# A change to a kernel

A Trainium2 kernel in raw Bass. Each change is traced through the code before it is run; then its result is given, and at the end why.

## The inputs

From the reference program:

~~~python
D_MODEL = 2048
BATCH = 1
SEQ = 512
DEPTH = 1
HEAD_DIM = 64
D_RWKV = 1024
D_FOX = D_MODEL - D_RWKV
H_RWKV = D_RWKV // HEAD_DIM
H_FOX = D_FOX // HEAD_DIM
D_DECAY_LORA = 64
D_AAA_LORA = 64
D_GATE_LORA = 160
D_FF = 4 * D_MODEL
D_PLE = 256
Q_BLOCK = 128
NORM_EPS = 1e-6
GN_EPS = 64e-5
N_SHIFT = 3 * D_RWKV + D_DECAY_LORA + D_AAA_LORA + D_GATE_LORA
D_IN = N_SHIFT + 3 * D_FOX + H_FOX
RWKV_SPLITS = [D_RWKV, 2 * D_RWKV, 3 * D_RWKV, 3 * D_RWKV + D_DECAY_LORA, 3 * D_RWKV + D_DECAY_LORA + D_AAA_LORA]
FOX_SPLITS = [D_FOX, 2 * D_FOX, 3 * D_FOX]
kernel_name = "hybrid_rwkv7_fox_parallel_heads"
_drawn_inputs = setup_inputs
def setup_inputs(seed: int = 0) -> dict:
    key = jax.random.key(seed)
    ks = jax.random.split(key, 32)
    f32 = jnp.float32
    def nrm(k, shape, scale):
        return jax.random.normal(k, shape, f32) * scale
    L = DEPTH
    return {
        "x": nrm(ks[0], (BATCH, SEQ, D_MODEL), 1.0),
        "p": nrm(ks[1], (DEPTH, BATCH, SEQ, D_PLE), 1.0),
        "norm_mix": 1.0 + nrm(ks[2], (L, D_MODEL), 0.02),
        "w_in": nrm(ks[3], (L, D_MODEL, D_IN), D_MODEL ** -0.5),
        "mu_shift": 0.5 + nrm(ks[4], (L, N_SHIFT), 0.1),
        "w0": nrm(ks[5], (L, D_RWKV), 0.5),
        "w2": nrm(ks[6], (L, D_DECAY_LORA, D_RWKV), D_DECAY_LORA ** -0.5),
        "a0": nrm(ks[7], (L, D_RWKV), 0.1),
        "a2": nrm(ks[8], (L, D_AAA_LORA, D_RWKV), D_AAA_LORA ** -0.5),
        "g2": nrm(ks[9], (L, D_GATE_LORA, D_RWKV), D_GATE_LORA ** -0.5),
        "k_k": 0.85 + nrm(ks[10], (L, D_RWKV), 0.02),
        "k_a": 1.0 + nrm(ks[11], (L, D_RWKV), 0.02),
        "r_k": nrm(ks[12], (L, H_RWKV, HEAD_DIM), 0.1),
        "gn_w": 1.0 + nrm(ks[13], (L, D_RWKV), 0.02),
        "gn_b": nrm(ks[14], (L, D_RWKV), 0.02),
        "b_f": 3.0 + nrm(ks[15], (L, H_FOX), 1.0),
        "q_norm": 1.0 + nrm(ks[16], (L, HEAD_DIM), 0.02),
        "k_norm": 1.0 + nrm(ks[17], (L, HEAD_DIM), 0.02),
        "w_out": nrm(ks[18], (L, D_MODEL, D_MODEL), D_MODEL ** -0.5),
        "norm_mlp": 1.0 + nrm(ks[19], (L, D_MODEL), 0.02),
        "w_ff1": nrm(ks[20], (L, D_MODEL, D_FF), D_MODEL ** -0.5),
        "w_ff2": nrm(ks[21], (L, D_FF, D_MODEL), D_FF ** -0.5),
        "norm_ple": 1.0 + nrm(ks[22], (L, D_MODEL), 0.02),
        "w_ple_gate": nrm(ks[23], (L, D_MODEL, D_MODEL), D_MODEL ** -0.5),
        "w_ple_proj": nrm(ks[24], (L, D_PLE, D_MODEL), D_PLE ** -0.5),
        "norm_final": 1.0 + nrm(ks[25], (D_MODEL,), 0.02),
    }
def setup_inputs(seed=0):
    import zlib
    import numpy as np
    out = dict(_drawn_inputs(seed))
    spreads = {}
    factors = {'norm_mix': 3.358,
     'a0': 2.994,
     'k_k': 200.0,
     'k_a': 5.58,
     'gn_w': 58.112,
     'gn_b': 62.768,
     'q_norm': 32.492,
     'k_norm': 37.654,
     'norm_mlp': 11.604,
     'norm_ple': 200.0,
     'norm_final': 20.369,
     'p': 8.0,
     'w_ple_gate': 8.0,
     'w_ple_proj': 8.0}
    for name, (base, spread) in spreads.items():
        noise = np.random.default_rng([zlib.crc32(name.encode()), seed]).standard_normal(out[name].shape)
        drawn = base * np.exp(spread * noise) if base else spread * noise
        out[name] = __import__('jax').numpy.asarray(drawn.astype(out[name].dtype))
    for name, factor in factors.items():
        out[name] = (out[name] * factor).astype(out[name].dtype)
    return out
~~~

## The kernel

This version passes the check below. Parts that the changes do not touch are left out, as marked.

~~~python
import numpy as np
from contextlib import ExitStack
import concourse.bass as bass
from concourse import mybir
F32 = mybir.dt.float32
F32R = mybir.dt.float32r
ALU = mybir.AluOpType
ACT = mybir.ActivationFunctionType
AX = mybir.AxisListType
P = 128
D = 2048
T = 512
KT = D // P
HD = 64
DR = 1024
NPAIR = DR // P
# ... lines 17 to 19 left out
C = 64
# ... lines 21 to 26 left out
Z_TILES = 50
Z_PAIR = 6
Z_COLUMNS = (DR, N_SHIFT, N_SHIFT + DR, N_SHIFT + 2 * DR, 0, 2 * DR)
Z_LEAD = 3
DECAY = float(np.exp(-0.5))
C_ID, C_ONE, C_MASK, C_LVT, C_LVL = 0, 128, 256, 384, 448
C_BLK, C_HEAD, C_CAUS = 832, 960, 974
# ... lines 34 to 68 left out
def build(nc, x, p, norm_mix, w_in, mu_shift, w0, w2, a0, a2, g2, k_k, k_a, r_k, gn_w, gn_b, b_f, q_norm,
# ... lines 70 to 72 left out
    def sg(name):
        if name not in sems:
            sems[name] = ctx.enter_context(nc.semaphore(name))
        return sems[name]
# ... lines 77 to 107 left out
    def const(c, n, parts=slice(0, P)):
        return cst[parts, c:c + n]
    ident, ones, eye2 = const(C_ID, P), const(C_ONE, P), const(C_EYE2, C)
    acc = [nc.alloc_psum_tensor(f"acc{i}", [P, T], F32) for i in range(2)]
    bank = [nc.alloc_psum_tensor(f"bank{i}", [P, T], F32) for i in range(6)]
# ... lines 113 to 140 left out
    at = [arena]
# ... lines 142 to 146 left out
    at = [arena]
# ... lines 148 to 156 left out
    vs = sb("vs", [P, T], at)
# ... lines 158 to 164 left out
    t2 = sb("t2", [P, T], at)
    ab = sb("ab", [P, NC, 4, C], at)
    bon = sb("bon", [P, T], at)
# ... lines 168 to 173 left out
    vtm = sb("vtm", [P, T // P, P], at)
# ... lines 175 to 179 left out
    og = sb("og", [P, T], at)
# ... lines 181 to 184 left out
    at = [once_at]
# ... lines 186 to 194 left out
    at = [(nc.sbuf_base + 63) // 64 * 64]
# ... lines 196 to 203 left out
    nm = sb("nm", [P, 5, NPAIR, C], at)
    xx = sb("xx", [P, 4, NPAIR, C], at)
    xf = sb("xf", [P, NPAIR, C], at)
    qt = sb("qt", [P, NPAIR, C], at)
# ... lines 208 to 211 left out
    at = [arena]
# ... lines 213 to 220 left out
    H = NPAIR // 2
    pairs = [slice(g * H, (g + 1) * H) for g in range(2)]
    p_b, x_b, t_b, w_b = bank[0:2], bank[2:4], acc, bank[4:6]
    heads = (slice(0, HD), slice(HD, P))
    def m3(b, n=NPAIR):
        return b.rearrange("p (n t) -> p n t", n=n)
    def low(b):
        return m3(b[:, 0:H * C], H)
# ... lines 229 to 237 left out
    at = [arena]
    spread4 = sb("spread4", [P, 4, P], at)
    assert at[0] <= after_state
    at = [after_y]
# ... lines 242 to 248 left out
    at = [(nc.sbuf_base + 63) // 64 * 64]
# ... lines 250 to 263 left out
    M_OUT = Z_TILES
    M_FF = M_OUT + KT
    M_GATE = M_FF + FG * 2 * KT
    logit_banks = [[bank[2][:, 0:P], bank[2][:, P:3 * P], bank[3][:, 0:3 * P], bank[4][:, :]],
                   [bank[1][:, 0:P], bank[0][:, 0:2 * P], bank[1][:, P:], bank[5][:, :]]]
# ... lines 269 to 275 stand in the diff
        def _(sp):
            def unit(slot, src, n):
                sp.wait_ge(sg("w_split"), n + 1)
                sp.dma_start(w_raw[:, slot, :, :], src).then_inc(sg(f"w_landed{slot}"), 16)
            def stream(view, row, column, m, tiles, outer=0):
                with sp.Fori(0, tiles // 2) as i:
# ... lines 282 to 286 left out
            sp.wait_ge(sg("cleared"), 1)
# ... lines 288 to 298 left out
            for f in range(KT):
# ... lines 300 to 307 left out
                if f >= 3:
                    for dst, src in others[(f - 3) * 2:(f - 2) * 2]:
                        sp.dma_start(dst, src).then_inc(sg("parameters_landed"), 16)
            for s in range(2):
                unit(s, w_in_v[:, s * UK:(s + 1) * UK, 3 * DR + P:3 * DR + 2 * P], Z_ODD + 2 + s)
            def pair_units(i, m, t):
                for s in range(2):
                    sp.wait_ge(sg("w_split"), i * (2 * Z_PAIR) + (Z_ODD + 2 * m + s + 1))
                    sp.sem_inc(sg("waits_taken"), 1)
                    sp.dma_start(w_raw[:, s, :, :], w_in_v[:, s * UK:(s + 1) * UK, bass.ds(i * P + (Z_COLUMNS[t] + (m - 2) // Z_PAIR * P), P)]).then_inc(
                        sg(f"w_landed{s}"), 16)
            def load_pair(i):
                sp.wait_ge(sg("side_inputs_used"), i + 1)
                sp.sem_inc(sg("waits_taken"), 1)
# ... lines 322 to 324 left out
                for k in range(2):
                    sp.dma_start(ncb[:, k, :], c_d[bass.ds(i * 2 + k, 1), :].broadcast_to([P, T])).then_inc(sg("side_landed"), 16)
# ... lines 327 to 332 left out
            for dst, src in ((xin_wa[:, 1:], z_d[0]), (xin_g[:, 1:], z_d[1]), (xin_h[:, 1:], zo_d[0:32, :]),
# ... lines 334 to 336 left out
                sp.dma_start(dst, src).then_inc(sg("once_landed"), 16)
# ... lines 338 to 343 left out
            for t in range(Z_LEAD):
                pair_units(NPAIR - 1, 2 + Z_LEAD + t, Z_LEAD + t)
# ... lines 346 to 350 left out
            sp.wait_ge(sg("unit_done"), 2 + Z_ODD + 2 * Z_TILES)
            def load_early(m):
                sp.dma_start(x_t[:, :, :, :], ab_d[:, m, 0:4:2, :, :]).then_inc(sg("early_landed"), 16)
            def load_chunk(c):
                sp.dma_start(x_c[:, :, :, :], ab_d[:, c, :, :, :]).then_inc(sg("chunk_landed"), 16)
                sp.dma_start(v_c[:, :, :], v_d[c]).then_inc(sg("chunk_landed"), 16)
            def load_r(c):
# ... lines 358 to 363 stand in the diff
            sp.wait_ge(sg("bonus_taken"), i + 1)
            sp.dma_start(v_d[:, :, i, :].rearrange("c p t -> p c t"), vs[:, :].rearrange("p (c t) -> p c t", c=NC)).then_inc(sg("features_stored"), 16)
            sp.dma_start(bonus_d[i, :, :], bon[:, :]).then_inc(sg("features_stored"), 16)
            sp.wait_ge(sg("fox_taken"), i + 2)
            sp.dma_start(fox_d[i, :, :], og[:, :]).then_inc(sg("fox_stored"), 16)
# ... lines 369 to 376 stand in the diff
            sp.dma_start(g2a[:, :], g2[0, 0:P, :]).then_inc(sg("output_landed"), 16)
            sp.dma_start(g2b[:, :], g2[0, P:P + 32, :]).then_inc(sg("output_landed"), 16)
            for k in range(4):
                sp.dma_start(yf[:, 2 * k:2 * k + 2, :], fox_d[2 * k:2 * k + 2, :, :].rearrange("n p t -> p n t")).then_inc(sg("output_landed"), 16)
            sp.wait_ge(sg("begun"), 2)
            load_early(2)
            for c in range(NC - 1):
                sp.wait_ge(sg("turned"), 3 * c + 3)
                load_chunk(c + 1)
                if c < NC - 2:
                    sp.wait_ge(sg("begun"), c + 3)
                    load_early(min(c + 3, NC - 1))
# ... lines 389 to 434 left out
        def _(pe):
            pe.sem_inc(sg("unit_done"), 2 + Z_ODD)
            pe.sem_inc(sg("x_transposed"), 4)
            pe.sem_inc(sg("ple_done"), 2)
            pe.sem_inc(sg("final_transposed"), 4)
            mm = nc.tensor.matmul
            def gemm(dst, hi, lo, n, width=P, ready=None, beside=None):
                for s in range(2):
                    pe.wait_ge(sg("w_split"), n + s + 3)
                    for k in range(UK):
                        kt = s * UK + k
                        if ready is not None and k == 0:
                            pe.wait_ge(sg("operand_split"), ready + (UK if s == 0 else KT))
# ... lines 448 to 455 left out
            def tiles(m, count, hi, lo, ready=None, outer=0, after=None, beside=None):
                with pe.Fori(0, count // 2) as i:
                    for b in range(2):
                        pe.wait_ge(sg("acc_taken"), i * 2 + outer + (m + b + 1))
# ... lines 460 to 462 left out
            def spread_sumsq(n):
                pe.wait_ge(sg("squares_summed"), 2 + KT * (n + 1))
                mm(bank[3][:, :], ones, sumsq[:, :], start=True, stop=True).then_inc(sg("sumsq_spread"), 1)
            pe.wait_ge(sg("first_landed"), 32)
            mm(bank[0][:, 0:16], prow[0:16, 0, :], ident[0:16, 0:16], start=True, stop=True).then_inc(sg("gain_transposed"), 1)
# ... lines 468 to 501 left out
            mm(bank[5][:, :], ones, sumsq[:, :], start=True, stop=True).then_inc(sg("sumsq_spread"), 1)
            tiles(0, 2, a_hi, a_lo)
            def pair_tiles(i, m, beside, count=Z_PAIR):
                for t in range(count):
                    pe.wait_ge(sg("acc_taken"), i * Z_PAIR + (m + t + 1))
                    gemm(acc[(m + t) % 2][:, :], a_hi, a_lo, i * (2 * Z_PAIR) + (Z_ODD + 2 * (m + t)), beside=lambda u: beside(i, 2 * t + u))
            def once(_, at):
                if at == 4:
                    pe.wait_ge(sg("f_cumulated"), 1)
                    for q in range(T // P):
                        last = mm(bank[0][:, q * 16:(q + 1) * 16], f1[:, q * P:(q + 1) * P], ident[0:16, 0:16], start=True, stop=True)
                    last.then_inc(sg("c_transposed"), 1)
            def logits(i):
                pe.wait_ge(sg("qk_ready"), i * 3 + 3)
                pe.wait_ge(sg("fv_ready"), i + 1)
                for q in range(T // P):
                    for k, ph in enumerate(heads):
                        mm(logit_banks[k][q], qh[ph, q * P:(q + 1) * P], kh[ph, 0:(q + 1) * P], start=True, stop=True).then_inc(sg("logits_done"), 1)
            def transpose_probs(i, k, banks=prob_banks):
                pe.wait_ge(sg("probs_ready"), i * 2 + (k + 1))
                for j, dst in enumerate(banks[k]):
# ... lines 523 to 533 stand in the diff
                pe.wait_ge(sg("lora_features_ready"), 1)
                pe.wait_ge(sg("fox_taken"), i + 1)
                mm(bank[0][:, :], wa_in[0:64, :], tx[0:64, :], start=True, stop=True)
                mm(bank[1][:, :], wa_in[64:128, :], tx[64:128, :], start=True, stop=True).then_inc(sg("lora_multiplied"), 1)
            def head_sums(i):
                pe.wait_ge(sg("k_squares_ready"), i + 1)
                pe.wait_ge(sg("qk_squares_ready"), i * 2 + 2)
                for n, src in enumerate((t1[:, :], sq[:, 0, :], sq[:, 1, :])):
                    last = mm(bank[5][32 * n:32 * n + 32, :], const(C_SEL, 32), src, start=True, stop=True)
                last.then_inc(sg("head_sums_done"), 1)
            def spread_rows(i):
                pe.wait_ge(sg("row_split"), i + 1)
                for n in range(3):
                    last = mm(bank[2 + n][:, :], spread_r[:, n, :], row_mix[0:96, :], start=True, stop=True)
                last.then_inc(sg("head_spread"), 1)
            def turn_values(i):
                pe.wait_ge(sg("fv_landed"), i * 16 + 16)
                pe.wait_ge(sg("sigmoids_ready"), i * 2 + 2)
# ... lines 552 to 570 stand in the diff
                last_side(i, at)
                if at == 8:
                    transpose_probs(i, 0)
                if at == 9.5:
                    transpose_probs(i, 1)
                if at == 10:
                    sum_bonus(i)
                if at == 10.5:
                    weigh_values(i)
            pair_tiles(0, 2, once, Z_LEAD)
            with pe.Fori(0, NPAIR - 1) as i:
# ... lines 582 to 588 stand in the diff
                return v if isinstance(v, int) else pe.snap(pe.to_reg(v))
            def settled():
                pe.wait_ge(sg("state_ready"), 1)
            def within(dst, lhs, rhs, a, b, start=True, stop=True):
                for j in range(H):
                    for q in range(2):
                        for g in range(2):
                            i, o = heads[q ^ (g & a)], heads[q ^ (g & b)]
                            last = mm(low(dst[g])[o, j, :], lhs(i, g * H + j), rhs(i, g * H + j),
                                      start=start and (stop or j == 0), stop=stop and (start or j == H - 1))
                return last
            def grown(dst, lhs, rhs, a, b, lv):
                for j in range(H):
                    for q in range(2):
                        for g in range(2):
                            i, o = heads[q ^ (g & a)], heads[q ^ (g & b)]
                            last = mm(low(dst[g])[o, j, :], lhs(i, g * H + j), rhs(i, g * H + j),
                                      start=lv == 1 and j == 0, stop=lv > 1 or j == H - 1, skip_group_check=lv > 1)
                return last
# ... lines 608 to 627 left out
            def begin(m):
                begin_rows()
                begin_turned()
            def begin_rows():
                to_time(w_b, lambda ph, n: x_t[ph, 0, n, :], lambda ph, n: x_t[ph, 1, n, :])
            def begin_turned():
                to_time(w_b, lambda ph, n: x_t[ph, 1, n, :], lambda ph, n: x_t[ph, 0, n, :], at=H * C).then_inc(sg("begun"), 1)
            def gram_of_b(dst):
                to_time(dst, lambda ph, n: x_c[ph, 2, n, :], lambda ph, n: x_c[ph, 1, n, :]).then_inc(sg("b_gram_done"), 1)
            def gram_of_k(n):
# ... lines 638 to 640 left out
                to_time(t_b, lambda ph, n: x_c[ph, 3, n, :], lambda ph, n: x_c[ph, 0:2, n, :], P).then_inc(sg("k_gram_done"), 1)
            def first(n, lv):
                masked, turned = value(5 * n + lv), value(2 * n + 2 if lv == 1 else 8 * n + 2 * (lv - 1))
                settled()
# ... lines 645 to 651 stand in the diff
                settled()
                pe.wait_ge(sg("q_ready"), taken)
                if lv > 1:
                    pe.wait_ge(sg("x_ready"), x_taken)
# ... lines 656 to 665 stand in the diff
                pe.wait_ge(sg("state_ready"), one)
                pe.wait_ge(sg("r2_done"), one)
                to_time(w_b, lambda ph, n: x_c[ph, 0, n, :], lambda ph, n: st[ph, feature(n), :], b=TURNED, start=False).then_inc(sg("r_done"), 1)
            def solve():
                within(w_b, lambda i, m: xf[i, m, :], lambda i, m: rr[i, m, :], TURNED, ROWS).then_inc(sg("sa_done"), 1)
            def output(one):
                for j in range(H):
                    for q in range(2):
                        for ph in heads:
                            last = mm(low(w_b[q])[ph, j, :], st[ph, q * H + j, :], r_c[ph, 2 * j + q, :], start=j == 0, stop=False)
# ... lines 676 to 678 left out
                to_features(w_b, lambda tp, m: tm[tp, 0, m, :], lambda tp, m: gk[tp, m, 1, :])
                to_features(w_b, lambda tp, m: sa[tp, m, :], lambda tp, m: gb[tp, m, :], stop=True).then_inc(sg("y_multiplied"), 1)
            def new_state():
                to_features(w_b, lambda tp, m: tm[tp, 2, m, :], lambda tp, m: tm[tp, 0, m, :], start=True)
                to_features(w_b, lambda tp, m: tm[tp, 1, m, :], lambda tp, m: sa[tp, m, :], stop=True).then_inc(sg("s_done"), 1)
# ... lines 684 to 699 stand in the diff
            with nc.Fori(0, NC - 1, engines=bass.OrderedEngineSet([pe.engine]), hint_back_edge=True, head_slot={pe.engine: 0}) as c:
                n, one, two = c + 1, value(c + 1), value(2 * c + 2)
                first(n, 1)
                pe.wait_ge(sg("state_summed"), two)
                turn(w_b[0], v_c[:, :, :])
                turn(w_b[1], x_c[:, 2, :, :])
# ... lines 706 to 708 left out
                gram_of_b(p_b)
                second(n, 1)
# ... lines 711 to 735 left out
                landed, begun = value(16 * c + 16), value(2 * c + 6)
                settled()
                pe.wait_ge(sg("begun_ready"), begun)
                pe.wait_ge(sg("raw_ready"), begun)
# ... lines 740 to 756 left out
            pe.wait_ge(sg("inverse_ready"), 2 * NC)
# ... lines 758 to 857 left out
        def _(act):
            act.sem_inc(sg("fox_taken"), 1)
# ... lines 860 to 918 left out
            def pair_tiles(i, m, beside, count=Z_PAIR):
                for t in range(count):
                    for s in range(2):
                        hi_unit(s, i, m + t + 1, a_turn=Z_PAIR)
                        beside(i, 2 * t + s + 1)
            def once(_, at):
# ... lines 925 to 943 left out
            def exps(i, k, rows=range(T // P)):
                for q in rows:
                    act.wait_ge(sg("logits_max_ready"), i * 8 + (4 * k + q + 1))
                    w = pr[:, k, q, 0:(q + 1) * P]
                    A(w, w, ACT.Exp, bias=nmx[:, k, q:q + 1], accum_out=rsum[:, k, q:q + 1]).then_inc(sg("exp_ready"), 1)
            def normalize(i, k):
                act.wait_ge(sg("sums_inverted"), i * 2 + (k + 1))
                for q in range(T // P):
                    w = pr[:, k, q, 0:(q + 1) * P]
                    last = A(w, w, ACT.Copy, scale=rinv[:, k, q:q + 1])
                last.then_inc(sg("probs_ready"), 1)
            def take_probs(i, k, banks=prob_banks):
                act.wait_ge(sg("probs_t_done"), i * 2 + (k + 1))
                for j, src in enumerate(banks[k]):
                    last = A(prts[k][:, j, j * P:], src, ACT.Copy)
                last.then_inc(sg("probs_t_taken"), 1)
# ... lines 960 to 979 left out
            def take_values(i):
                act.wait_ge(sg("fv_done"), i + 1)
                A(vtm[:, :, :], bank[0][:, :].rearrange("p (q n) -> p q n", q=4), ACT.Copy).then_inc(sg("fv_ready"), 1)
            def store_features(i):
                act.wait_ge(sg("features_made"), i + 1)
                act.dma_start(ab_d[:, :, :, bass.ds(i, 1), :].rearrange("p c k a t -> p (c k) (a t)"), ab[:, :, :, :].rearrange("p c k t -> p (c k) t")).then_inc(sg("ab_stored"), 16)
            def store_early(i):
                act.wait_ge(sg("features_made"), i + 1)
                for k in (0, 2):
                    act.dma_start(ab_d[:, :, k, bass.ds(i, 1), :].rearrange("p c a t -> p c (a t)"), ab[:, :, k, :]).then_inc(sg("ab_stored"), 16)
            def store_values(i):
                act.wait_ge(sg("bonus_taken"), i + 1)
                act.dma_start(v_d[:, :, bass.ds(i, 1), :].rearrange("c p a t -> p c (a t)"), vs[:, :].rearrange("p (c t) -> p c t", c=NC)).then_inc(sg("features_stored"), 16)
                act.dma_start(bonus_d[bass.ds(i, 1), :, :].rearrange("a p t -> (a p) t"), bon[:, :]).then_inc(sg("features_stored"), 16)
            def store_fox(i):
                act.wait_ge(sg("heads_done"), i + 1)
                act.wait_ge(sg("fox_stored"), i * 16 + 16)
                A(og[:, :], bank[2][:, :], ACT.Copy).then_inc(sg("fox_taken"), 1)
                act.wait_ge(sg("fox_taken"), i + 2)
                act.dma_start(fox_d[bass.ds(i, 1), :, :].rearrange("a p t -> (a p) t"), og[:, :]).then_inc(sg("fox_stored"), 16)
            def side(i, at):
# ... lines 1001 to 1029 left out
            def last_side(i, at):
                if at == 1:
                    square_qk(i)
                if at == 2:
                    gate_decays(i)
                    head_roots(i)
                if at == 3:
                    decays(i)
                if at == 4:
                    take_values(i)
                if at == 5:
                    store_early(i)
# ... lines 1042 to 1055 stand in the diff
            def take_raw(g):
                A(raw[:, pairs[g], :], m3(w_b[g][:, H * C:], H), ACT.Copy).then_inc(sg("raw_ready"), 1)
            def take_q(n, lv):
                act.wait_ge(sg("q_done"), 5 * n + lv)
                A(qt[:, pairs[1], :], low(p_b[1]), ACT.Copy).then_inc(sg("q_ready"), 1)
            def evict(n, lv):
                if lv < 5:
# ... lines 1063 to 1073 stand in the diff
            def take_sa(c):
                act.wait_ge(sg("sa_done"), c + 1)
                A(sa[:, pairs[0], :], low(w_b[0]), ACT.Copy).then_inc(sg("sa_ready"), 1)
            def take_y(c):
                act.wait_ge(sg("y_multiplied"), c + 1)
                A(y_all[:, 0::2, c * C:(c + 1) * C], low(w_b[0]), ACT.Copy).then_inc(sg("y_taken"), 1)
            act.wait_ge(sg("begun"), 1)
            take_raw(1)
            act.wait_ge(sg("begun_ready"), 1)
            take_raw(0)
# ... lines 1084 to 1090 stand in the diff
                    turned(c, 0)
                    turned(c, 1)
                evict(n, 1)
# ... lines 1094 to 1103 left out
                act.wait_ge(sg("begun"), m + 1)
# ... lines 1105 to 1107 left out
                act.wait_ge(sg("begun_ready"), 2 * m + 1)
# ... lines 1109 to 1120 left out
            def fox_hi():
                act.wait_ge(sg("output_landed"), 16 * 10)
                for n in range(NPAIR):
                    A(a_hi[:, NPAIR + n, :], yf[:, n, :], ACT.Copy).then_inc(sg("operand_hi_ready"), 1)
# ... lines 1125 to 1136 left out
            def y_hi(k):
                act.wait_ge(sg("y_finished"), k + 1)
                A(a_hi[:, k, :], y_all[:, k, :], ACT.Copy).then_inc(sg("operand_hi_ready"), 1)
# ... lines 1140 to 1154 left out
            def hidden(g):
                def body(i, b):
                    act.wait_ge(sg("relu_squared"), 2 * i + g * KT + (b + 1))
                    settled()
                    A(a_hi[:, bass.ds(2 * i + b, 1), :], sq[:, b:b + 1, :], ACT.Copy).then_inc(sg("operand_hi_ready"), 1)
# ... lines 1160 to 1207 left out
        def _(dve):
# ... lines 1209 to 1217 left out
            def chained(i, steps):
                chain[1], chain[2] = i, steps
                return chain[0] + steps
            def unchained(turns, end):
                assert end == chain[0], f"steps a turn: {chain[0] - end + chain[2]}"
                chain[0] += chain[2] * (turns - 1)
                chain[1], chain[2] = 0, 0
# ... lines 1225 to 1282 left out
                V.tensor_tensor(ev[:, b, :], acc[b][:, :], rstd[:, :], ALU.mult).then_inc(sg("acc_taken"), 1)
            stage(0, 2, body=project)
            def pair_tiles(i, m, beside, count=Z_PAIR):
                for t in range(count):
                    b = (m + t) % 2
                    for s in range(2):
                        lo_unit(s, i * (2 * Z_PAIR) + (Z_ODD + 2 * (m + t + 1) + s))
                        if s:
                            dve.wait_ge(sg("unit_done"), i * (2 * Z_PAIR) + (2 + Z_ODD + 2 * (m + t + 1)))
                            dve.wait_ge(sg(f"ev_free{b}"), i * 48 + 16 * ((m + t) // 2 + 1))
                            V.tensor_tensor(ev[:, b, :], acc[b][:, :], rstd[:, :], ALU.mult).then_inc(sg("acc_taken"), 1)
                        beside(i, 2 * t + s + 1)
# ... lines 1295 to 1297 left out
            def once(_, at):
# ... lines 1299 to 1312 left out
                if at == 4:
                    dve.wait_ge(sg("cleared"), 7)
                    shift(t1[:, :], xin_wa, pc("mu", 24)).then_inc(sg("lora_shifted"), 1)
                    dve.wait_ge(sg("lora_shifted"), 1)
                    shift(t2[:, :], xin_g, pc("mu", 25)).then_inc(sg("lora_shifted"), 1)
# ... lines 1318 to 1326 left out
            def softmax(i, k, rows=range(T // P)):
                for q in rows:
                    src, w = logit_banks[k][q], (q + 1) * P
                    if k == 0 and q == 0:
                        dve.wait_ge(sg("side_landed"), i * 64 + 64)
                    dve.wait_ge(sg("logits_done"), i * 8 + (8 if k else 2 * max(q, 1) + 2))
                    then(V.scalar_tensor_tensor(pr[:, k, q, 0:w], src, cq[:, q, bass.ds(i * 2 + k, 1)], ncb[:, k, 0:w], ALU.add, ALU.add))
                    then(V.tensor_tensor(pr[:, k, q, q * P:w], pr[:, k, q, q * P:w], const(C_CAUS, P), ALU.add))
                    then(V.reduce_max(mx[:, k, q:q + 1], pr[:, k, q, 0:w], AX.X))
                    V.tensor_scalar(nmx[:, k, q:q + 1], mx[:, k, q:q + 1], -1.0, None, ALU.mult).then_inc(sg("logits_max_ready"), 1)
            def invert_sums(i, k):
                dve.wait_ge(sg("exp_ready"), i * 8 + (4 * k + 4))
                V.reciprocal(rinv[:, k, :], rsum[:, k, :]).then_inc(sg("sums_inverted"), 1)
            def key_squares(i):
                dve.wait_ge(sg("kin_landed"), i * 16 + 16)
                then(shift(ks[:, :], kin, pc("mu", i + 8)))
                then(V.tensor_scalar(kk[:, :], ks[:, :], pc("k_k", i), None, ALU.mult))
                V.tensor_tensor(t1[:, :], kk[:, :], kk[:, :], ALU.mult).then_inc(sg("k_squares_ready"), 1)
            def floor_rows(i):
                dve.wait_ge(sg("head_sums_done"), i + 1)
                V.tensor_scalar(hrt[0:96, :], bank[5][0:96, :], cst[0:96, C_ROW:C_ROW + 1], cst[0:96, C_ROW + 1:C_ROW + 2], ALU.mult,
                                ALU.max).then_inc(sg("head_means_ready"), 1)
            def sum_decays(i):
                dve.wait_ge(sg("sigmoids_ready"), i * 2 + 2)
                then(V.tensor_tensor_scan(cum[:, :], reset[:, :], lw[:, :], 0.0, ALU.mult, ALU.add))
                V.tensor_tensor(lw[:, :], cum[:, :], lw[:, :], ALU.subtract).then_inc(sg("cum_ready"), 1)
            def invert_rows(i):
                dve.wait_ge(sg("head_roots_ready"), i + 1)
                V.reciprocal(hrt[0:96, :], hrt[0:96, :]).then_inc(sg("head_inverse_ready"), 1)
            def split_rows(rows, n):
                dve.wait_ge(sg("head_inverse_ready"), n + 1)
                V.tensor_copy(row_hi[rows, :], hrt[rows, :]).then_inc(sg("head_rows_ready"), 1)
                dve.wait_ge(sg("head_rows_ready"), n + 1)
                V.scalar_tensor_tensor(row_mix[rows, :], row_hi[rows, :].bitcast(F32), cst[rows, C_LOW:C_LOW + 1], hrt[rows, :], ALU.mult,
                                       ALU.add).then_inc(sg("row_split"), 1)
            def keys(i):
                then(V.tensor_scalar(t1[:, :], av[:, :], -1.0, pc("k_a", i), ALU.add, ALU.mult))
                then(V.scalar_tensor_tensor(km[:, :], t1[:, :], 1.0, ks[:, :], ALU.add, ALU.mult))
            def scale_heads(i):
                dve.wait_ge(sg("head_spread"), i + 1)
                V.tensor_tensor(kk[:, :], kk[:, :], bank[2][:, :], ALU.mult).then_inc(sg("qk_ready"), 1)
                V.scalar_tensor_tensor(qh[:, :], qin[:, :], qs[:, :], bank[3][:, :], ALU.mult, ALU.mult).then_inc(sg("qk_ready"), 1)
                V.scalar_tensor_tensor(kh[:, :], k_in[:, :], par[:, 121:122], bank[4][:, :], ALU.mult, ALU.mult).then_inc(sg("qk_ready"), 1)
            def receptance(i):
                dve.wait_ge(sg("rin_landed"), i * 16 + 16)
                then(shift(rs[:, :], rin, pc("mu", i)))
                V.scalar_tensor_tensor(t2[:, :], rs[:, :], pc("r_k", i), km[:, :], ALU.mult, ALU.mult).then_inc(sg("rk_ready"), 1)
            def decayed_keys(i):
                dve.wait_ge(sg("ab_stored"), i * 16 + 16)
                dve.wait_ge(sg("exps_ready"), i * 3 + 3)
                dve.wait_ge(sg("qk_ready"), i * 3 + 1)
                V.scalar_tensor_tensor(ab[:, :, 0, :], by_chunk(kk), -1.0, by_chunk(lw), ALU.mult, ALU.mult)
                then(V.tensor_tensor(dif[:, :], kk[:, :], av[:, :], ALU.mult))
                then(V.tensor_tensor(ab[:, :, 2, :], by_chunk(dif), by_chunk(cum), ALU.mult))
            def decayed_rest(i):
# ... lines 1382 to 1450 stand in the diff
                    V.tensor_tensor(qt[:, pairs[g], :], low(p_b[g]), eye2[:, None, :].broadcast_to([P, H, C]), ALU.add).then_inc(sg("q_ready"), 1)
            def take_q(n, lv):
                dve.wait_ge(sg("q_done"), 5 * n + lv)
                V.tensor_copy(qt[:, pairs[0], :], low(p_b[0])).then_inc(sg("q_ready"), 1)
            def take_xt(n, lv):
                dve.wait_ge(sg("xt_done"), 4 * n + lv)
                V.tensor_copy(xx[:, 2, pairs[1], :], low(t_b[1])).then_inc(sg("xt_ready"), 1)
            def take_b_gram(g, src):
                V.tensor_tensor(gb[:, pairs[g], :], low(src[g]), const(C_MASK + C, C)[:, None, :].broadcast_to([P, H, C]), ALU.mult).then_inc(sg("b_gram_ready"), 1)
            def take_k_gram(n):
                dve.wait_ge(sg("k_gram_done"), n + 1)
                for g in range(2):
                    V.tensor_tensor(gk[:, pairs[g], :, :].rearrange("p n a t -> p n (a t)"), m3(t_b[g][:, :], H),
                                    const(C_MASK, P)[:, None, :].broadcast_to([P, H, P]), ALU.mult).then_inc(sg("k_gram_ready"), 1)
            def take_r(c):
                dve.wait_ge(sg("r_done"), c + 1)
                V.tensor_copy(rr[:, pairs[1], :], low(w_b[1])).then_inc(sg("r_ready1"), 1)
            def take_sa(c):
                dve.wait_ge(sg("sa_done"), c + 1)
                V.tensor_copy(sa[:, pairs[1], :], low(w_b[1])).then_inc(sg("sa_ready"), 1)
            def take_y(c):
                dve.wait_ge(sg("y_multiplied"), c + 1)
                V.tensor_copy(y_all[:, 1::2, c * C:(c + 1) * C], low(w_b[1])).then_inc(sg("y_taken"), 1)
            def sum_state(c):
                dve.wait_ge(sg("state_ready"), c + 1)
                dve.wait_ge(sg("s_done"), c + 1)
                for q in range(2):
# ... lines 1478 to 1488 stand in the diff
                first_q(n)
                if c >= 0:
                    dve.wait_ge(sg("b_gram_done"), c + 1)
                    for g in range(2):
                        take_b_gram(g, p_b)
                take_xt(n, 1)
# ... lines 1495 to 1500 stand in the diff
                take_q(n, 3)
                take_xt(n, 3)
                begin(m, 0)
                take_q(n, 4)
                begin(m, 1)
# ... lines 1506 to 1529 left out
            def inverse_roots(i):
                dve.wait_ge(sg("head_sums_done"), NPAIR + i + 1)
                V.tensor_scalar(hrt[:, :], bank[5][:, :], 1.0 / HD, GN_EPS, ALU.mult, ALU.add).then_inc(sg("head_means_ready"), 1)
# ... lines 1533 to 1535 left out
            def scale(i):
                for n in range(NB):
                    y = y_all[:, NB * i + n, :]
                    dve.wait_ge(sg("head_spread"), NPAIR + NB * i + n + 1)
                    V.tensor_tensor(y, y, bank[n][:, :], ALU.mult).then_inc(sg("y_scaled"), 1)
            def finish(k):
# ... lines 1542 to 1545 left out
                V.tensor_tensor(y, y, bank[k % NB][:, :], ALU.mult).then_inc(sg("y_finished"), 1)
            def split(k):
                if k == 0:
                    dve.wait_ge(sg("fox_split_too"), UK // 2)
                    dve.sem_inc(sg("operand_split"), UK)
                dve.wait_ge(sg("operand_hi_ready"), KT + UK + k + 1)
                V.tensor_tensor(a_lo[:, k, :], y_all[:, k, :], a_hi[:, k, :].bitcast(F32), ALU.subtract).then_inc(sg("operand_split"), 1)
            def grow_half(m):
                f = slice(m, m + 1)
                dve.wait_ge(sg("unit_done"), 2 + Z_ODD + 2 * M_OUT + m + 1)
                V.tensor_tensor(h[:, f, :], h[:, f, :], acc[m % 2][:, :].rearrange("p (a t) -> p a t", a=1), ALU.add).then_inc(sg("half_taken"), 1)
# ... lines 1557 to 1574 left out
            def grown(hi, lo, gain, n_h, n_op, n_acc):
                def body(i, b):
                    grow(i, b)
                    dve.wait_ge(sg("acc_taken"), 2 * i + (n_acc + b + 3))
                    dve.sem_inc(sg("h_ready"), 1)
                    fold(hi, lo, gain, 2 * i + b, 2 * i + (b + n_op))
                return body
# ... lines 1582 to 1592 left out
                    V.scalar_tensor_tensor(ev[:, b, :], acc[b][:, :], 0.0, rstd[:, :], ALU.max, ALU.mult).then_inc(sg("acc_taken"), 1)
# ... lines 1594 to 1617 left out
                V.tensor_tensor(ev[:, b, :], acc[b][:, :], rstd[:, :], ALU.mult).then_inc(sg("acc_taken"), 1)
# ... lines 1619 to 1716 left out
            G.tensor_copy(xx[:, 0:2, :, :], eye2[:, None, None, :].broadcast_to([P, 2, NPAIR, C])).then_inc(sg("cleared"), 1)
# ... lines 1718 to 1761 left out
~~~

## The check

Each version is built for the chip and then run in the instruction-level simulator with its race detector on. The run must end, and the outputs must be finite and agree with the reference within bounds. A version can fail by a data race, a semaphore race, a deadlock, NaN or inf, wrong values, a read of memory that it has not written, or a refusal by the build. The simulator fills memory that was never written with NaN and refuses most reads of bytes that still belong to an earlier tile.

## Change 1, to the kernel above

~~~diff
--- before.py
+++ after.py
@@ -269,7 +269,7 @@
     prob_banks = [[bank[2][:, :], bank[3][:, P:], bank[4][:, 0:2 * P], bank[3][:, 0:P]],
                   [bank[0][:, :], bank[5][:, P:], bank[1][:, 0:2 * P], bank[5][:, 0:P]]]
     last_prob_banks = [prob_banks[0][0:2] + [acc[0][:, 0:2 * P], bank[3][:, 0:P]],
-                       [bank[0][:, :], bank[1][:, P:], acc[1][:, 0:2 * P], bank[1][:, 0:P]]]
+                       [bank[0][:, :], bank[1][:, P:], bank[2][:, 0:2 * P], bank[1][:, 0:P]]]
     prts = [prt, pr[:, 0, :, :]]
     with nc.Block() as block:
         @block.sync
@@ -358,6 +358,8 @@
                 sp.dma_start(r_c[:, :, :], ab_d[:, c, 1, :, :]).then_inc(sg("r_landed"), 16)
             load_early(0)
             i = NPAIR - 1
+            sp.wait_ge(sg("begun"), 1)
+            load_early(1)
             sp.wait_ge(sg("features_made"), i + 2)
             for k in (1, 3):
                 sp.dma_start(ab_d[:, :, k, i, :], ab[:, :, k, :]).then_inc(sg("features_stored"), 16)
@@ -369,8 +371,6 @@
             sp.wait_ge(sg("features_stored"), 32 * NPAIR + 64)
             load_chunk(0)
             load_r(0)
-            sp.wait_ge(sg("begun"), 1)
-            load_early(1)
             sp.wait_ge(sg("fox_stored"), 16 * NPAIR + 16)
             for k in range(4):
                 sp.dma_start(yb[:, 2 * k:2 * k + 2, :], bonus_d[2 * k:2 * k + 2, :, :].rearrange("n p t -> p n t")).then_inc(sg("output_landed"), 16)
@@ -523,11 +523,11 @@
                     for q in range(j, T // P):
                         last = nc.tensor.transpose(dst[:, (q - j) * P:(q - j + 1) * P], pr[:, k, q, j * P:(j + 1) * P], ident)
                 last.then_inc(sg("probs_t_done"), 1)
-            def weigh_values(i):
+            def weigh_values(i, dst=bank[2]):
                 pe.wait_ge(sg("probs_t_taken"), i * 2 + 2)
                 for j in range(T // P):
                     for k, ph in enumerate(heads):
-                        last = mm(bank[2][ph, j * P:], vtm[:, j, ph], prts[k][:, j, j * P:], start=j == 0, stop=j == T // P - 1)
+                        last = mm(dst[ph, j * P:], vtm[:, j, ph], prts[k][:, j, j * P:], start=j == 0, stop=j == T // P - 1)
                 last.then_inc(sg("heads_done"), 1)
             def lora(i):
                 pe.wait_ge(sg("side_landed"), i * 64 + 64)
@@ -552,19 +552,18 @@
                 for q in range(T // P):
                     last = nc.tensor.transpose(bank[0][:, q * P:(q + 1) * P], v_in[:, q * P:(q + 1) * P], ident)
                 last.then_inc(sg("fv_done"), 1)
-            def sum_bonus(i):
+            def sum_bonus(i, dst=bank[3]):
                 pe.wait_ge(sg("probs_t_taken"), i * 2 + 1)
                 pe.wait_ge(sg("rk_ready"), i + 1)
-                mm(bank[3][:, :], const(C_BLK, P), t2[:, :], start=True, stop=True).then_inc(sg("bonus_summed"), 1)
+                mm(dst[:, :], const(C_BLK, P), t2[:, :], start=True, stop=True).then_inc(sg("bonus_summed"), 1)
             def last_side(i, at):
                 if at == 2:
                     lora(i)
                 if at == 2.5:
                     head_sums(i)
                 if at == 4:
+                    turn_values(i)
                     spread_rows(i)
-                if at == 4.5:
-                    turn_values(i)
                 if at == 5:
                     logits(i)
             def side(i, at):
@@ -582,7 +581,7 @@
                 pair_tiles(i, 2 + Z_LEAD, side)
             i = NPAIR - 1
             pair_tiles(i, 2 + Z_LEAD, last_side, Z_LEAD)
-            pe.wait_ge(sg("acc_taken"), 2 + Z_TILES)
+            pe.wait_ge(sg("acc_taken"), 1 + Z_TILES)
             transpose_probs(i, 0, last_prob_banks)
             ROWS, TURNED = 0, 1
             def value(v):
@@ -645,7 +644,7 @@
                 pe.wait_ge(sg("begun_ready" if lv == 1 else "xt_ready"), turned)
                 pe.wait_ge(sg("n_ready"), masked)
                 old = 0 if lv == 1 else 2
-                within(p_b, lambda i, m: nm[i, lv - 1, m, :], lambda i, m: xx[i, old, m, :], ROWS, ROWS if lv == 1 else TURNED).then_inc(sg("q_done"), 1)
+                within(p_b, lambda i, m: nm[i, lv - 1, m, :], lambda i, m: xx[i, old, m, :], ROWS, TURNED).then_inc(sg("q_done"), 1)
             def second(n, lv, follows=True):
                 taken, x_taken = value(10 * n + 2 * lv), value(8 * n + 2 * (lv - 1))
                 done = value(2 * n)
@@ -656,10 +655,10 @@
                 elif follows:
                     pe.wait_ge(sg("k_gram_ready"), done)
                     pe.wait_ge(sg("inverse_ready"), done)
-                old, a = (1, ROWS) if lv == 1 else (3, TURNED)
+                old = 1 if lv == 1 else 3
                 if lv < 5:
-                    grown(t_b, lambda i, m: xx[i, old, m, :], lambda i, m: qt[i, m, :], a, ROWS, lv).then_inc(sg("xt_done"), 1)
-                grown(x_b, lambda i, m: qt[i, m, :], lambda i, m: xx[i, old, m, :], a, TURNED, lv).then_inc(sg("x_done"), 1)
+                    grown(t_b, lambda i, m: xx[i, old, m, :], lambda i, m: qt[i, m, :], TURNED, ROWS, lv).then_inc(sg("xt_done"), 1)
+                grown(x_b, lambda i, m: qt[i, m, :], lambda i, m: xx[i, old, m, :], TURNED, ROWS, lv).then_inc(sg("x_done"), 1)
             def right_side(one):
                 within(w_b, lambda i, m: gk[i, m, 0, :], lambda i, m: tm[i, 0, m, :], ROWS, TURNED, stop=False).then_inc(sg("r2_done"), 1)
                 settled()
@@ -684,16 +683,21 @@
             pe.wait_ge(sg("logits_max_ready"), i * 8 + 8)
             pe.wait_ge(sg("early_landed"), 16)
             begin(0)
+            pe.wait_ge(sg("probs_t_taken"), i * 2 + 1)
             transpose_probs(i, 1, last_prob_banks)
-            weigh_values(i)
-            sum_bonus(i)
             for lv in range(1, 6):
+                if lv == 1:
+                    pe.wait_ge(sg("probs_t_taken"), i * 2 + 2)
                 first(0, lv)
                 if lv == 1:
+                    pe.wait_ge(sg("raw_ready"), 2)
+                    weigh_values(i, w_b[1])
+                    sum_bonus(i, w_b[0])
+                    pe.wait_ge(sg("acc_taken"), 2 + Z_TILES)
+                second(0, lv, follows=False)
+                if lv == 3:
                     pe.wait_ge(sg("bonus_taken"), NPAIR)
                     pe.wait_ge(sg("fox_taken"), NPAIR + 1)
-                second(0, lv, follows=False)
-                if lv == 3:
                     pe.wait_ge(sg("early_landed"), 32)
                     begin(1)
             gram_of_k(0)
@@ -1042,14 +1046,15 @@
                     exps(i, 0)
                     exps(i, 1, range(0, 1))
                     normalize(i, 0)
-                    exps(i, 1, range(1, 4))
+                    exps(i, 1, range(1, 3))
+                    take_probs(i, 0, last_prob_banks)
+                    exps(i, 1, range(3, 4))
+                    normalize(i, 1)
             pair_tiles(0, 2, once, Z_LEAD)
             with act.Fori(0, NPAIR - 1) as i:
                 pair_tiles(i, 2 + Z_LEAD, side)
             i = NPAIR - 1
             pair_tiles(i, 2 + Z_LEAD, last_side, Z_LEAD)
-            normalize(i, 1)
-            take_probs(i, 0, last_prob_banks)
             def turned(c, k):
                 act.wait_ge(sg("turned"), 3 * c + k + 1)
                 A(by_time(tm[:, k, :, :]), w_b[k % 2][:, :].rearrange("p (j h t) -> p j h t", h=2, t=C), ACT.Copy).then_inc(sg("turns_taken"), 1)
@@ -1063,11 +1068,11 @@
                     act.wait_ge(sg("xt_done"), 4 * n + lv)
                     A(xx[:, 2, pairs[0], :], low(t_b[0]), ACT.Copy).then_inc(sg("xt_ready"), 1)
                 act.wait_ge(sg("x_done"), 5 * n + lv)
-                for g in range(2):
-                    if lv < 5:
-                        A(xx[:, 3, pairs[g], :], low(x_b[g]), ACT.Copy).then_inc(sg("x_ready"), 1)
-                    else:
-                        A(xf[:, pairs[g], :], low(x_b[g]), ACT.Copy).then_inc(sg("inverse_ready"), 1)
+                dst, ready = (xx[:, 3, :, :], "x_ready") if lv < 5 else (xf[:, :, :], "inverse_ready")
+                A(dst[:, pairs[0], :], low(x_b[0]), ACT.Copy).then_inc(sg(ready), 1)
+                for q, ph in enumerate(heads):
+                    last = A(dst[heads[1 - q], pairs[1], :], low(x_b[1])[ph, :, :], ACT.Copy)
+                last.then_inc(sg(ready), 1)
             def take_r(c):
                 act.wait_ge(sg("r_done"), c + 1)
                 A(rr[:, pairs[0], :], low(w_b[0]), ACT.Copy).then_inc(sg("r_ready0"), 1)
@@ -1084,7 +1089,7 @@
             take_probs(NPAIR - 1, 1, last_prob_banks)
             act.wait_ge(sg("heads_done"), NPAIR)
             act.wait_ge(sg("fox_stored"), 16 * NPAIR)
-            A(og[:, :], bank[2][:, :], ACT.Copy).then_inc(sg("fox_taken"), 1)
+            A(og[:, :], w_b[1][:, :], ACT.Copy).then_inc(sg("fox_taken"), 1)
             for c in range(-1, NC - 1):
                 n, m = c + 1, c + 2
                 if c >= 0:
@@ -1382,69 +1387,24 @@
                 V.tensor_tensor(ab[:, :, 1, :], by_chunk(rs), by_chunk(e_in), ALU.mult)
                 then(V.tensor_tensor(ab[:, :, 3, :], by_chunk(km), by_chunk(cum), ALU.mult))
                 dve.sem_inc(sg("features_made"), 1)
-            def values(i):
+            def values(i, summed=bank[3]):
                 dve.wait_ge(sg("vin_landed"), i * 16 + 16)
                 dve.wait_ge(sg("features_stored"), i * 32 + 32)
                 then(shift(vs[:, :], vin, pc("mu", i + 16)))
                 dve.wait_ge(sg("bonus_summed"), i + 1)
-                V.scalar_tensor_tensor(bon[:, :], bank[3][:, :], float(HD), vs[:, :], ALU.mult, ALU.mult).then_inc(sg("bonus_taken"), 1)
-            def early_side(i, at):
-                if at == 1:
-                    key_squares(i)
-                if at == 2:
-                    sum_decays(i)
-                    floor_rows(i)
-                    invert_rows(i)
-                if at == 3:
-                    split_rows(slice(0, 96), i)
-                    keys(i)
-                if at == 4:
-                    scale_heads(i)
-            def side(i, at):
-                early_side(i, at)
-                if at == 5:
-                    softmax(i, 0, range(0, 3))
-                if at == 6:
-                    softmax(i, 0, range(3, 4))
-                    softmax(i, 1, range(0, 1))
-                    invert_sums(i, 0)
-                    softmax(i, 1, range(1, 2))
-                if at == 7:
-                    softmax(i, 1, range(2, 4))
-                    invert_sums(i, 1)
-                    dve.wait_ge(sg("logits_max_ready"), i * 8 + 8)
-                    dve.sem_inc(sg("side_inputs_used"), 1)
-                if at == 8:
-                    receptance(i)
-                if at == 9:
-                    decayed_keys(i)
-                    decayed_rest(i)
-                if at == 10:
-                    values(i)
-            def last_side(i, at):
-                early_side(i, at)
-                if at == 4:
-                    decayed_keys(i)
-                    dve.sem_inc(sg("features_made"), 1)
-                if at == 5:
-                    softmax(i, 0)
-                    softmax(i, 1, range(0, 1))
-                    invert_sums(i, 0)
-                    softmax(i, 1, range(1, 4))
-                    invert_sums(i, 1)
-            pair_tiles(0, 2, once, Z_LEAD)
-            with dve.Fori(0, NPAIR - 1) as i:
-                end = chained(i, 37)
-                pair_tiles(i, 2 + Z_LEAD, side)
-            unchained(NPAIR - 1, end)
-            i = NPAIR - 1
-            pair_tiles(i, 2 + Z_LEAD, last_side, Z_LEAD)
+                V.scalar_tensor_tensor(bon[:, :], summed[:, :], float(HD), vs[:, :], ALU.mult, ALU.mult).then_inc(sg("bonus_taken"), 1)
             first_masks = const(C_LVT, 2 * C).bitcast(mybir.dt.int32).rearrange("p (k t) -> p k t", k=2)[:, :, None, :].broadcast_to([P, 2, H, C])
             def begin(m, g):
                 dve.wait_ge(sg("begun"), m + 1)
                 if g == 1:
                     dve.wait_ge(sg("raw_ready"), 2 * m + 1)
-                V.copy_predicated(xx[:, 0:2, pairs[g], :], first_masks, w_b[g][:, :].rearrange("p (k n t) -> p k n t", k=2, n=H)).then_inc(sg("begun_ready"), 1)
+                if g == 0:
+                    V.copy_predicated(xx[:, 0:2, pairs[g], :], first_masks, w_b[g][:, :].rearrange("p (k n t) -> p k n t", k=2, n=H)).then_inc(sg("begun_ready"), 1)
+                else:
+                    V.copy_predicated(xx[:, 0, pairs[g], :], first_masks[:, 0, :, :], m3(w_b[g][:, 0:H * C], H))
+                    for q, ph in enumerate(heads):
+                        last = V.copy_predicated(xx[heads[1 - q], 1, pairs[g], :], first_masks[ph, 1, :, :], m3(w_b[g][:, H * C:], H)[ph, :, :])
+                    last.then_inc(sg("begun_ready"), 1)
             def first_q(n):
                 dve.wait_ge(sg("q_done"), 5 * n + 1)
                 for g in range(2):
@@ -1478,11 +1438,7 @@
                     V.tensor_tensor(sn[:, pairs[q], :], st[:, pairs[q], :], low(w_b[q]), ALU.add).then_inc(sg("state_summed"), 1)
             dve.sem_inc(sg("state_summed"), 2)
             receptance(NPAIR - 1)
-            dve.wait_ge(sg("cleared"), 8)
-            for g in range(2):
-                begin(0, g)
             decayed_rest(NPAIR - 1)
-            values(NPAIR - 1)
             dve.wait_ge(sg("state_ready"), 1)
             for c in range(-1, NC - 1):
                 n, m = c + 1, c + 2
@@ -1495,6 +1451,8 @@
                 if c >= 0:
                     take_r(c)
                 take_q(n, 2)
+                if c < 0:
+                    values(NPAIR - 1, w_b[0])
                 take_xt(n, 2)
                 if c >= 0:
                     take_sa(c)
~~~

### Trace

1. Hunks in order.
- `last_prob_banks[1][2]` goes from `acc[1][:, 0:2 * P]` to `bank[2][:, 0:2 * P]`.
- Sync: `load_early(1)` and its `begun` wait move before the `features_made` wait.
- PE `weigh_values` and `sum_bonus` gain `dst`; `turn_values` moves to `at == 4`, before `spread_rows`.
- PE `acc_taken` wait drops to `1 + Z_TILES` = 51.
- PE `first`/`second` change half flags (ROWS, TURNED) on `p_b`, `t_b`, `x_b`.
- PE startup: waits on `probs_t_taken`, then `weigh_values` into `w_b[1]` (bank 5) and `sum_bonus` into `w_b[0]` (bank 4) between `first(0, 1)` and `second(0, 1)`.
- ACT `last_side`: `take_probs(i, 0)` and `normalize(i, 1)` move into `at == 5` or its neighbour; the trailing copies go.
- ACT `evict`: pair half 1 is written in two partition-crossed copies.
- ACT: `og` is copied from `w_b[1]`.
- DVE: `values` gains `summed`; `early_side`, `side`, `last_side`, both straight `pair_tiles` calls and the `dve.Fori` go; `begin` changes for g == 1.
- DVE: `cleared` wait, `begin(0, g)` and `values` leave the startup; `values(NPAIR - 1, w_b[0])` enters at c < 0.

2. Bank layout. `prob_banks` part 1 for the last pair now takes bank 0, bank 1 and bank 2[0:256]. Does bank 2 collide with part 0, which also uses bank 2? PE now has `pe.wait_ge(sg("probs_t_taken"), i * 2 + 1)` = 15 before `transpose_probs(i, 1, last_prob_banks)`, and ACT increments that after copying part 0 out. That line orders the reuse.

3. PE `acc_taken` at 51. Part 0 still uses `acc[0]`. Tile m + t alternates accumulators; the last tile index is 49, in `acc[1]`, so 51 counts the takes through tile 48, in `acc[0]` (the two initial tiles and the passing `2 + Z_TILES` = 52 fix the offset of 2). `acc[1]` belongs to `t_b`, first written in `second(0, 1)`, and the new wait for 52 sits just before it. The narrowing is consistent, provided DVE delivers those increments.

4. Startup banks. `weigh_values(i, w_b[1])` overwrites bank 5, whose raw Gram data are read by DVE `begin(0, 1)` and ACT `take_raw(1)`. `first(0, 1)` waits `begun_ready` at value(2) = 2, and `raw_ready` 2 is waited explicitly. Those two waits close the write, and they make `begun_ready` = 2 a requirement.

5. Crossed halves. `begin` for g == 1 writes `heads[1 - q]` of `xx[:, 1, pairs[1]]`; `evict` does likewise with `xx[:, 3]`, and `first` uses TURNED output at every level. Since `within` sends group 1 to `heads[q ^ 1]`, the `q` result of group 1 lands crossed. `take_q` copies it as it lies, and `grown` with a = TURNED reads the crossed contraction rows. The flags look mutually consistent. Mask and data in the split predicated copy share their starting partition, the mask being in SBUF and the data in PSUM, so the two-SBUF-input quadrant rule does not arise.

6. Who now performs DVE `begin(0, g)`? The removed lines were
`for g in range(2):` / `begin(0, g)`. The printed remaining calls are `begin(m, 0)` and `begin(m, 1)` inside `for c in range(-1, NC - 1)` with `m = c + 2`: first trip c = -1 gives m = 1. No printed line calls `begin(0, ...)`. The increments of `begun_ready` are in DVE `begin`, and ACT waits `begun_ready` 1 before `take_raw(0)`. DVE's loop for c = -1 starts with `first_q(0)`, waiting `q_done` 1, which comes from `first(0, 1)`, which waits `begun_ready` 2. PE waits for DVE and DVE waits for PE: a cycle.

7. Could the removed block have moved elsewhere? Header arithmetic: the hunk is -1382,69 +1387,24, a loss of 45 lines, and the offset goes from +5 before it to 5 - 45 = -40. The next header is -1478 +1438, offset -40. No further DVE insertion lies between, and the final hunk adds only the c < 0 `values`. The headers leave no room for a replacement.

8. What DVE drops with that block, run by hand. After `stage(0, 2, body=project)` DVE defines `pair_tiles`, `once` and the rest, but no call of `pair_tiles` survives. The next DVE work is `dve.sem_inc(sg("state_summed"), 2)`, then `receptance(NPAIR - 1)`, which waits `rin_landed` at 7 * 16 + 16 = 128.

9. Other engines at their first trip. PE still runs `pair_tiles(0, 2, once, Z_LEAD)`: t = 0 waits `acc_taken` >= 3, t = 1 >= 4, t = 2 >= 5. Printed DVE `acc_taken` increments outside `pair_tiles` are `project` for two tiles and the much later feed-forward and gate stages. So the supply for tile after tile stops: `V.tensor_tensor(ev[:, b, :], acc[b][:, :], ...)` in `pair_tiles` is never executed. Its `lo_unit` calls, with the weight splitting that feeds `w_split`, stop as well (the body of `lo_unit` is left out).

10. Any other increment that might release PE? Even if `acc_taken` had a starting credit, 48 further tiles would each need a take, ending with the waits for 51 and 52. ACT and SP printed lines increment it nowhere. `once` on PE also waits `f_cumulated`, which belongs to the projection features, and `softmax`, `scale_heads` and `key_squares` on DVE no longer run, so `qk_ready`, `k_squares_ready` and `logits_max_ready` stay low.

11. Can DVE leave step 8's wait? `rin_landed` at 128 asks for all eight pair loads. SP `load_pair(i)` waits `side_inputs_used` >= i + 1, whose per-pair increment was `dve.sem_inc(sg("side_inputs_used"), 1)` in the removed `side`. With at most an initial credit the later loads of `load_pair` are not issued; the loads that raise `rin_landed` are in left-out lines, and DVE likely stays at `receptance`. This also keeps DVE from running on into `decayed_rest` or `values` on unwritten tiles, so no NaN or stale read precedes.

12. Does a race or a build refusal come first? The chain counters: without `chained`/`unchained`, the steps are counted straight, and the assertion in `unchained` is not reached. Unused `once` is legal Python. The early DVE increment of `state_summed` is consumed much later. Nothing in the surviving early work is newly unordered.

13. Weighing. The new PSUM reuse and crossed halves trace cleanly, but DVE no longer takes the projection tiles nor begins chunk 0. On every schedule PE stops for want of `acc_taken`, DVE stops at `rin_landed` 128, and SP stops on `side_inputs_used`. The forecast is that the instructions wait on each other for ever.

Verdict before the run: it deadlocks (chance of passing: 3 in 100).

### Result

The version deadlocked.

~~~text
DeadlockException: Deadlock detected!
simulate(): machine quiescent with 48 timeline(s) still parked — deadlock:
  core 0 I-1126: parked on SemWait { wait: SyncWait { sync_type: semaphore, id: 109, ant_name: Some("w_split"), wait_mode: sem_ge_imm, wait_value: Some(11), wait_reg: None }, receive_overhead_ns: 29 }
  core 0 I-1143: parked on DeviceA
~~~

## Trying a fix

Steps 6 and 8 to 9 found this: the cut message's parked `w_split` wait for 11 fits DVE's lost `lo_unit` calls. `Z_ODD` is left out, so its exact tile is unconfirmed. The repair must restore the DVE pair schedule and `begin(0, g)`, keeping `values` late.

~~~diff
--- before.py
+++ after.py
@@ -1394,4 +1394,55 @@
                 dve.wait_ge(sg("bonus_summed"), i + 1)
                 V.scalar_tensor_tensor(bon[:, :], summed[:, :], float(HD), vs[:, :], ALU.mult, ALU.mult).then_inc(sg("bonus_taken"), 1)
+            def early_side(i, at):
+                if at == 1:
+                    key_squares(i)
+                if at == 2:
+                    sum_decays(i)
+                    floor_rows(i)
+                    invert_rows(i)
+                if at == 3:
+                    split_rows(slice(0, 96), i)
+                    keys(i)
+                if at == 4:
+                    scale_heads(i)
+            def side(i, at):
+                early_side(i, at)
+                if at == 5:
+                    softmax(i, 0, range(0, 3))
+                if at == 6:
+                    softmax(i, 0, range(3, 4))
+                    softmax(i, 1, range(0, 1))
+                    invert_sums(i, 0)
+                    softmax(i, 1, range(1, 2))
+                if at == 7:
+                    softmax(i, 1, range(2, 4))
+                    invert_sums(i, 1)
+                    dve.wait_ge(sg("logits_max_ready"), i * 8 + 8)
+                    dve.sem_inc(sg("side_inputs_used"), 1)
+                if at == 8:
+                    receptance(i)
+                if at == 9:
+                    decayed_keys(i)
+                    decayed_rest(i)
+                if at == 10:
+                    values(i)
+            def last_side(i, at):
+                early_side(i, at)
+                if at == 4:
+                    decayed_keys(i)
+                    dve.sem_inc(sg("features_made"), 1)
+                if at == 5:
+                    softmax(i, 0)
+                    softmax(i, 1, range(0, 1))
+                    invert_sums(i, 0)
+                    softmax(i, 1, range(1, 4))
+                    invert_sums(i, 1)
+            pair_tiles(0, 2, once, Z_LEAD)
+            with dve.Fori(0, NPAIR - 1) as i:
+                end = chained(i, 37)
+                pair_tiles(i, 2 + Z_LEAD, side)
+            unchained(NPAIR - 1, end)
+            i = NPAIR - 1
+            pair_tiles(i, 2 + Z_LEAD, last_side, Z_LEAD)
             first_masks = const(C_LVT, 2 * C).bitcast(mybir.dt.int32).rearrange("p (k t) -> p k t", k=2)[:, :, None, :].broadcast_to([P, 2, H, C])
             def begin(m, g):
@@ -1439,4 +1490,7 @@
             dve.sem_inc(sg("state_summed"), 2)
             receptance(NPAIR - 1)
+            dve.wait_ge(sg("cleared"), 8)
+            for g in range(2):
+                begin(0, g)
             decayed_rest(NPAIR - 1)
             dve.wait_ge(sg("state_ready"), 1)
~~~

The restored calls again split weights, take all projection tiles and supply the softmax and feature semaphores. `begin(0, g)` brings `begun_ready` to 2 before `first_q(0)` waits for PE. The restored bodies still issue the 37 chained steps. The new ACT order and late `values` trace without a cycle. The main risks are faults the early stop hid: the crossed copies, or late `vs` and `bon` writes against left-out buffer overlaps. Chance of passing: 77 in 100.

The patched version passed the check.

The run confirms that the restored vector-engine calls and `begin(0, g)` suffice with the rest of the change; no hunk was tested alone, and the patched version was not run on a chip. It is a cure. The forecast's restored calls "take all projection tiles" is false: they take 3 + 7 * 6 + 3 = 48, and `project` takes the first two.

## Why change 1 failed

The deciding rule, from the code, is that a wait needs enough increments, each of which some engine will reach, to bring the semaphore to its count. Before the change, the vector engine's `pair_tiles` calls matched those of the tensor and scalar engines, and `begin(0, g)` stood between `receptance(NPAIR - 1)` and `decayed_rest(NPAIR - 1)`. A chip would hang too (not run); the Trainium skill's page on debugging hangs lists unsatisfiable semaphore waits as a cause.

The trace in hindsight. Step 9 decided it, noting that tile takes and `lo_unit` calls stop; step 7's header arithmetic (45 lines lost, offset +5 to -40) recounts correctly. Step 13's "PE stops for want of `acc_taken`" is likely false: the 52 wait over 50 tiles implies a credit of 2, `project` adds 2, and 4 clears the waits of 3 and 4. The missing split then likely stops tile 3's `gemm` at its `w_split` wait. Step 13's "SP stops on `side_inputs_used`" rests on left-out lines; sync may park at `w_split` earlier. Step 6's missing `begin(0, g)` is a real second block, likely not reached in the failing run; the patched version has it after `receptance(NPAIR - 1)`. The crossed halves of step 5 stand unchanged in the patched version.

To carry over. When a diff removes a block of helper definitions from one engine's program, list the calls removed with them and check that every semaphore those calls incremented still reaches the count that each remaining wait, on any engine, asks for.
